# A change to a kernel

A Trainium2 kernel in raw Bass for eight cores. Each change is traced through the code before it is run; then its result is given, and at the end why.

## The inputs

From the reference program:

~~~python
D_MODEL = 1024
BATCH = 8
SEQ = 2048
DEPTH = 1
DEC_BATCH = 128
DEC_SEQ = 1
PAST_LEN = 16384
PAGE_SIZE = 128
PLE_DIM = 256
MIX_WIDTH = D_MODEL
GLA_HEADS = 4
GLA_WIDTH = MIX_WIDTH // 2
GLA_DV = GLA_WIDTH // GLA_HEADS
GLA_DK = GLA_DV // 2
GLA_RANK = 16
GLA_GATE_NORM = 16.0
GLA_CHUNK = 64
CONV_WIDTH = MIX_WIDTH - GLA_WIDTH
CONV_GROUPS = 8
CONV_K = 3
D_FF = ((8 * D_MODEL // 3 + 127) // 128) * 128
EPS = 1e-6
N_NORMS = 8
SPLIT_SIZES = (GLA_HEADS * GLA_DK, GLA_HEADS * GLA_DK, GLA_WIDTH, GLA_WIDTH, GLA_RANK, CONV_WIDTH, CONV_WIDTH, CONV_WIDTH)
IN_COLS = sum(SPLIT_SIZES)
kernel_name = "hymba_gla_shortconv_macaron_decoder_step"
def setup_inputs(seed: int = 0) -> dict:
    key = jax.random.key(seed)
    ks = jax.random.split(key, 24)
    nrm = lambda k, shape, scale: jax.random.normal(k, shape, jnp.float32) * scale
    D = D_MODEL
    return {
        "x_prompt": nrm(ks[0], (BATCH, SEQ, D), 1.0),
        "x_sample": nrm(ks[1], (DEC_BATCH, DEC_SEQ, D), 1.0),
        "state_gla": nrm(ks[2], (DEPTH, DEC_BATCH, GLA_HEADS, GLA_DK, GLA_DV), 1.0),
        "state_conv": nrm(ks[3], (DEPTH, DEC_BATCH, CONV_K - 1, CONV_WIDTH), 1.0),
        "p_prompt": nrm(ks[4], (DEPTH, BATCH, SEQ, PLE_DIM), 1.0),
        "p_sample": nrm(ks[5], (DEPTH, DEC_BATCH, DEC_SEQ, PLE_DIM), 1.0),
        "norm_g": 1.0 + nrm(ks[6], (DEPTH, N_NORMS, D), 0.05),
        "w_in": nrm(ks[7], (DEPTH, D, IN_COLS), D ** -0.5),
        "w_gate_up": nrm(ks[8], (DEPTH, GLA_RANK, GLA_HEADS * GLA_DK), GLA_RANK ** -0.5),
        "b_gate": nrm(ks[9], (DEPTH, GLA_HEADS * GLA_DK), 0.1),
        "gla_norm_g": 1.0 + nrm(ks[10], (DEPTH, GLA_DV), 0.05),
        "conv_w": nrm(ks[11], (DEPTH, CONV_K, CONV_WIDTH), CONV_K ** -0.5),
        "w_out": nrm(ks[12], (DEPTH, MIX_WIDTH, D), MIX_WIDTH ** -0.5),
        "ffn1_gate": nrm(ks[13], (DEPTH, D, D_FF), D ** -0.5),
        "ffn1_up": nrm(ks[14], (DEPTH, D, D_FF), D ** -0.5),
        "ffn1_down": nrm(ks[15], (DEPTH, D_FF, D), D_FF ** -0.5),
        "ffn2_gate": nrm(ks[16], (DEPTH, D, D_FF), D ** -0.5),
        "ffn2_up": nrm(ks[17], (DEPTH, D, D_FF), D ** -0.5),
        "ffn2_down": nrm(ks[18], (DEPTH, D_FF, D), D_FF ** -0.5),
        "w_ple_proj": nrm(ks[19], (DEPTH, PLE_DIM, D), PLE_DIM ** -0.5),
        "w_ple_gate": nrm(ks[20], (DEPTH, D, D), D ** -0.5),
    }
~~~

## The kernel

This version passes the check below. Parts that the changes do not touch are left out, as marked.

~~~python
import contextlib
import numpy as np
import concourse.bass as bass
import concourse.mybir as mybir
from concourse.bass_utils import run_bass_kernel_spmd
F32 = mybir.dt.float32
F32R = mybir.dt.float32r
AF = mybir.ActivationFunctionType
ALU = mybir.AluOpType
NCORES = 8
D = 1024
SEQ = 2048
NS = 16
DFF = 2816
NJ = DFF // 128
PLE = 256
EPS = 1e-6
NTOK = SEQ + NS
TILES = [344] * 6
AHEAD = 6.0
RUN = 20.0
NWS = 20
COMPUTE = ("pe", "act", "dve", "pool")
C_ID, C_MK, C_ONE, C_EPS = 0, 128, 256, 384
C_W = 392
C_OD, C_OV, C_UN, C_LN, C_NI = 0, 128, 256, 384, 512
CR_W = 640
class Ref:
    __slots__ = ("base", "lo", "hi", "ap")
    def __init__(self, base, lo, hi, ap):
        self.base, self.lo, self.hi, self.ap = base, lo, hi, ap
class Buf:
    def __init__(self, name, t, P, W):
        self.name, self.t, self.P, self.W = name, t, P, W
    def v(self, lo, hi, p0=0, p1=None, r=False, a=None, sl=None):
        p1 = self.P if p1 is None else p1
        ap = self.t[p0:p1, lo:hi]
        if r:
            ap = ap.bitcast(F32R)
        if a is not None:
            ap = ap.rearrange("p (a b) -> p a b", a=a)
            if sl is not None:
                ap = ap[:, :, sl[0]:sl[1]]
        return Ref(self.name, lo, hi, ap)
class Prog:
    def __init__(self, nc, stack):
        self.nc, self.stack = nc, stack
        self.streams = {e: [] for e in ("pe", "act", "dve", "pool", "sp")}
        self.seq = {e: 0 for e in COMPUTE}
        self.esem = {e: stack.enter_context(nc.semaphore("s_" + e)) for e in COMPUTE}
        self.dsem, self.dcount = {}, {}
        self.known = {e: {} for e in self.streams}
        self.recs = {}
# ... lines 54 to 56 left out
        self.free = {e: 0.0 for e in self.streams}
        self.link = 0.0
        self.table = None
    def sbuf(self, name, P, W):
        t = self.stack.enter_context(self.nc.sbuf_tensor("sb_" + name, [P, W], F32))
        return Buf(name, t, P, W)
    def psum(self, name):
        t = self.stack.enter_context(self.nc.psum_tensor("ps_" + name, [128, 512], F32))
        self.psum_names.add(name)
        return Buf(name, t, 128, 512)
    def _deps_read(self, r, deps, eng):
        ps = r.base in self.psum_names
        for rec in self.recs.get(r.base, []):
            if ps or (rec[0] < r.hi and r.lo < rec[1]):
                if rec[2] is not None:
                    deps.add(rec[2])
                if ps:
                    for k_, v_ in rec[3].items():
                        if not (k_[0] == "e" and k_[1] == eng):
                            deps.add((k_[0], k_[1], v_))
    def _deps_write(self, w, deps):
        ps = w.base in self.psum_names
        for rec in self.recs.get(w.base, []):
            if ps or (rec[0] < w.hi and w.lo < rec[1]):
                if rec[2] is not None:
                    deps.add(rec[2])
                for k_, v_ in rec[3].items():
                    deps.add((k_[0], k_[1], v_))
    def _reg_read(self, r, tok):
        covered = False
        for rec in self.recs.setdefault(r.base, []):
            if rec[0] < r.hi and r.lo < rec[1]:
                k_ = (tok[0], tok[1])
                rec[3][k_] = max(rec[3].get(k_, 0), tok[2])
                covered = True
        if not covered:
            self.recs[r.base].append([r.lo, r.hi, None, {(tok[0], tok[1]): tok[2]}])
    def _reg_write(self, w, tok):
        lst = self.recs.setdefault(w.base, [])
        lst[:] = [rec for rec in lst if not (w.lo <= rec[0] and rec[1] <= w.hi)]
        lst.append([w.lo, w.hi, tok, {}])
    def ready(self, eng, reads, writes):
        deps = set()
        for r in reads:
            self._deps_read(r, deps, eng)
        for w in writes:
            self._deps_write(w, deps)
        return max([self.done.get(d, 0.0) for d in deps if not (d[0] == "e" and d[1] == eng == "pe")] + [0.0]) + 0.1
    def op(self, eng, fn, reads=(), writes=(), dma=None, ndma=1, is_output=False, dur=None, table=None):
        deps = set()
        for r in reads:
            self._deps_read(r, deps, eng)
        for w in writes:
            self._deps_write(w, deps)
        if dma is None:
            self.seq[eng] += 1
            tok = ("e", eng, self.seq[eng])
        else:
            if dma not in self.dsem:
                self.dsem[dma] = self.stack.enter_context(self.nc.semaphore("d_" + dma))
# ... lines 117 to 144 left out
        for key, val in need.items():
# ... lines 146 to 154 left out
    def finish_waits(self, eng="sp"):
        need = {}
        for d in self.out_tokens:
            key = (d[0], d[1])
            need[key] = max(need.get(key, 0), d[2])
        self.streams[eng].append((sorted(need.items()), None, None, 0))
    def emit(self, block):
        prog = self
        def sem(key):
            return prog.esem[key[1]] if key[0] == "e" else prog.dsem[key[1]]
        def run(engname, e):
            for waits, fn, tok, ndma in prog.streams[engname]:
                for key, val in waits:
                    e.wait_ge(sem(key), val)
                if fn is None:
                    continue
                res = fn(e)
                if tok[0] == "e":
                    ins = res[-1] if isinstance(res, (list, tuple)) else res
                    ins.then_inc(prog.esem[tok[1]], 1)
                else:
                    lst = res if isinstance(res, (list, tuple)) else [res]
                    assert len(lst) == ndma
                    for ins in lst:
                        ins.then_inc(prog.dsem[tok[1]], 16)
        @block.tensor
        def _(e):
            run("pe", e)
        @block.scalar
        def _(e):
            run("act", e)
        @block.vector
        def _(e):
            run("dve", e)
        @block.gpsimd
        def _(e):
            run("pool", e)
        @block.sync
        def _(e):
            run("sp", e)
class Tile:
    def __init__(self, idx, t0, n, ns):
        self.idx, self.t0, self.n, self.ns = idx, t0, n, ns
        self.npr = n - ns
        self.chunks = []
        lo = 0
# ... lines 201 to 204 left out
        o = {}
        o["om"] = 0
        o["E"] = 8 * n
        o["kt"] = 10 * n
# ... lines 209 to 211 left out
        o["sp"] = 18 * n
        o["kz"] = 16 * n + max(512 * len(self.chunks), 2 * n + 256 * len(self.chunks))
        o["p"] = 8 * n
        self.o = o
        self.words = max(NJ * n, o["kz"] + 512)
class Stream:
    def __init__(self, name, h, xn, W, rs, rq, sq, sb):
        self.name, self.h, self.xn, self.W, self.rs, self.rq, self.sq, self.sb = name, h, xn, W, rs, rq, sq, sb
        self.wi = 0
        self.rT = None
        self.tasks = []
        self.pin = None
        self.uc = None
        self.rel = 0
        self.nsq = 0
        self.work = 0.0
        self.end = 0.0
        self.stage = 0
def build_program():
    nc = bass.Bass("TRN2", target_bir_lowering=False)
    def din(name, shape):
        return nc.dram_tensor(name, list(shape), F32, kind="ExternalInput").ap()
    def dout(name, shape):
        return nc.dram_tensor(name, list(shape), F32, kind="ExternalOutput").ap()
# ... lines 236 to 256 left out
    y_d = dout("y", (D, NTOK))
    glap_d = dout("gla_p", (2, 128, 128))
    convp_d = dout("conv_p", (2, 512))
    glas_d = dout("gla_s", (2, 128, NS * 128))
    convs_d = dout("conv_s", (NS, 1024))
    tiles = []
    t0 = 0
    for i, n in enumerate(TILES):
        tiles.append(Tile(i, t0, n, NS if i == len(TILES) - 1 else 0))
        t0 += n
    assert t0 == NTOK
    NMAX = max(TILES)
    WMAX = max(t.words for t in tiles)
    with contextlib.ExitStack() as stack:
        P = Prog(nc, stack)
        cst = P.sbuf("cst", 128, C_W)
        csr = P.sbuf("csr", 128, CR_W)
        ngl = P.sbuf("ngl", 128, 64)
        nglh = P.sbuf("nglh", 128, 64)
        sm = P.sbuf("sm", 128, 16)
        wgu = P.sbuf("wgu", 16, 256)
        bgb = P.sbuf("bgb", 128, 256)
        wrs = P.sbuf("wrs", 128, 128)
        Sst = P.sbuf("Sst", 128, 256)
        Sr = [P.sbuf(f"Sr{i}", 128, 256) for i in range(2)]
        carry = P.sbuf("carry", 128, 8)
        tas = [P.sbuf(f"ta{i}", 128, 512) for i in range(3)]
        tbs = [P.sbuf(f"tb{i}", 128, 512) for i in range(2)]
        ucxs = [P.sbuf(f"ucx{i}", 128, NMAX + 2) for i in range(2)]
        vts = P.sbuf("vts", NS, 512)
        scb = P.sbuf("scb", 128, 4 * 2 * NS)
        cso = P.sbuf("cso", 128, 4 * 2 * NS)
        banks = [P.psum(f"bank{i}") for i in range(8)]
        streams = []
        for i, nm in enumerate("AB"):
            streams.append(Stream(nm, P.sbuf("h" + nm, 128, 8 * NMAX), P.sbuf("xn" + nm, 128, 8 * NMAX),
                                  P.sbuf("W" + nm, 128, WMAX), P.sbuf("rs" + nm, 128, NMAX), P.sbuf("rq" + nm, 128, NMAX),
                                  P.sbuf("sq" + nm, 128, max(4 * NMAX, 1024)), banks[i]))
        for s_ in streams:
            s_.rT = P.sbuf("rT" + s_.name, 128, 4)
            s_.uc = ucxs[streams.index(s_)]
        RW = nc.sbuf_bytes_remaining // 4 - 16
        RW -= RW % 8
        WR = P.sbuf("wring", 128, RW)
        block = stack.enter_context(nc.Block())
        rot = {"bank": 0, "ta": 0, "tb": 0, "am": 0, "oq": 0, "uc": 0}
        def ring(key, items):
            t = items[rot[key] % len(items)]
            rot[key] += 1
            return t
        held = set()
        cur = [streams[0]]
        last = {}
        def nb(hold=False):
            b = min((b_ for b_ in banks[2:] if b_.name not in held), key=lambda b_: (P.ready("pe", [], [b_.v(0, 512)]), last.get(b_.name, 0)))
            rot["bank"] += 1
            last[b.name] = rot["bank"]
            if hold:
                held.add(b.name)
            return b
        def hold():
            while 6 - len(held) < 2:
                yield None
            return nb(True)
        def drop(b):
            held.discard(b.name)
        def ta():
            return ring("ta", tas)
        def tb():
            return ring("tb", tbs)
        def dma_in(eng, name, dst, src):
            P.op(eng, lambda e: e.dma_start(out=dst.ap, in_=src), writes=[dst], dma=name)
        def dma_out(name, dst_ap, src):
            P.op("sp", lambda e: e.dma_start(out=dst_ap, in_=src.ap), reads=[src], dma=name, is_output=True)
        def mms(groups, cover, extra=()):
            def fn(e):
                for out, pairs, first, last in groups:
                    n_ = len(pairs)
                    for i, (a, b) in enumerate(pairs):
                        ins = e.matmul(out.ap, a.ap, b.ap, start=(first and i == 0), stop=(last and i == n_ - 1))
                return ins
            rd = list(extra)
            for g in groups:
                for a, b in g[1]:
                    rd += [a, b]
            us = sum(max(0.06 if a.ap.shape[-1] <= 16 else 0.111, (g[0].hi - g[0].lo) * 0.456e-3) for g in groups for a, b in g[1])
            P.op("pe", fn, reads=rd, writes=[cover], dur=us)
            cur[0].work += us
        def mm(out, pairs, first=True, last=True):
            mms([(out, pairs, first, last)], out)
        def transposes(items, cover):
            def fn(e):
                for out, in_, idn in items:
                    ins = e.transpose(out.ap, in_.ap, idn.ap)
                return ins
            rd = []
            for _, i, d in items:
                rd += [i, d]
            P.op("pe", fn, reads=rd, writes=[cover], dur=0.25 * len(items))
        def act(out, in_, func, bias=None, scale=None):
            kw, rd = {}, [in_]
            for k, v in (("bias", bias), ("scale", scale)):
                if v is not None:
                    kw[k] = v.ap if isinstance(v, Ref) else v
                    if isinstance(v, Ref):
                        rd.append(v)
            table = "silu" if func in (AF.Silu, AF.Tanh) else "ln" if func in (AF.Ln, AF.Exp) else None
            P.op("act", lambda e: e.activation(out=out.ap, in_=in_.ap, func=func, **kw), reads=rd, writes=[out], table=table)
        def tt(out, in0, in1, op, eng="dve"):
            P.op(eng, lambda e: e.tensor_tensor(out=out.ap, in0=in0.ap, in1=in1.ap, op=op), reads=[in0, in1], writes=[out])
        def stt(out, in0, scalar, in1, op0, op1):
            sc = scalar.ap if isinstance(scalar, Ref) else scalar
            rd = [in0, in1] + ([scalar] if isinstance(scalar, Ref) else [])
            P.op("dve", lambda e: e.scalar_tensor_tensor(out=out.ap, in0=in0.ap, scalar=sc, in1=in1.ap, op0=op0, op1=op1),
                 reads=rd, writes=[out])
        def ts(out, in0, s1, s2, op0, op1):
            P.op("dve", lambda e: e.tensor_scalar(out=out.ap, in0=in0.ap, scalar1=s1, scalar2=s2, op0=op0, op1=op1),
                 reads=[in0], writes=[out])
        def cp(out, in_, eng="dve"):
            if eng == "act":
                act(out, in_, AF.Copy)
            else:
                P.op(eng, lambda e: e.tensor_copy(out=out.ap, in_=in_.ap), reads=[in_], writes=[out])
        def memset(ref, val=0.0, eng="dve"):
            P.op(eng, lambda e: e.memset(ref.ap, val), writes=[ref])
        ident = lambda k=128: cst.v(C_ID, C_ID + k, 0, k)
# ... lines 383 to 385 left out
        gvec = lambda g, c, half=False: (nglh if half else ngl).v(g * 8 + c, g * 8 + c + 1)
        def halves(d, blk):
            return [(d, blk, 0, 1024), (d, blk, 1024, 2048)]
        def ffn_w(f):
            o = []
            for j in range(NJ):
                o += [(fA_d[f], j, 1024, 2048), (fA_d[f], j, 0, 1024)]
            return o + [(fB_d[f], mh, 0, 1408) for mh in range(16)]
# ... lines 394 to 406 left out
        def ple_w():
            o = []
            for m2 in range(4):
                o += halves(wpg_d, m2) + [(wpp_d, m2, 0, 512)]
            return o
# ... lines 412 to 417 left out
        def pump(limit=None):
            freed = min(s.rel for s in streams)
            while wst["issued"] < len(order):
                i = wst["issued"]
                if i - freed >= NWS or (limit is not None and i >= limit):
                    return
                d, blk, w0, w1 = order[i]
                words = w1 - w0
                lo = wst["pos"]
                if lo + words > RW:
                    lo = 0
                if any(place[k][0] < lo + words and lo < place[k][1] for k in range(freed, i)):
                    return
                place.append((lo, lo + words))
                wst["pos"] = lo + words
                wst["issued"] += 1
                dst = WR.v(lo, lo + words, r=True)
                src = d[blk * 128:(blk + 1) * 128, w0:w1]
                P.op("pool", (lambda o, s: lambda e: e.dma_start(out=o.ap, in_=s))(dst, src), reads=gate0 if i == 2 else (), writes=[dst],
                     dma=f"ws{i % NWS}")
        def get(S, d, blk, w0=0):
            i = S.wi
            assert order[i][0] is d and order[i][1] == blk and order[i][2] == w0, (i, blk)
            while True:
                pump()
                if i < wst["issued"]:
                    break
                yield None
            S.wi += 1
            base, top = place[i]
            w = lambda lo, hi: WR.v(base + lo, base + hi, r=True)
            w.all = WR.v(base, top)
            return w
        def release(S):
            S.rel = S.wi if S.pin is None else min(S.wi, S.pin)
            pump()
        def later(S, eng, reads, fn):
            S.tasks.append((eng, reads, fn))
        def run_task(S):
            eng, reads, fn = S.tasks.pop(0)
            fn()
        def drain(S):
            while S.tasks:
                run_task(S)
        def xall(S, n):
            return S.xn.v(0, 8 * n)
        def hv(S, c, n):
            return S.h.v(c * n, (c + 1) * n)
        def xv(S, c, n, r=True):
            return S.xn.v(c * n, (c + 1) * n, r=r)
        def wv_(S, T, name, lo, hi, p0=0, p1=128, r=True, **kw):
            return S.W.v(T.o[name] + lo, T.o[name] + hi, p0, p1, r=r, **kw)
        def two(ref, n):
            return Ref(ref.base, ref.lo, ref.hi, ref.ap.rearrange("p (a b) -> p a b", a=2))
        def both(ref, n):
            return Ref(ref.base, ref.lo, ref.hi, ref.ap.unsqueeze(1).to_broadcast([128, 2, n]))
        def pe(reads, writes=(), hot=False):
            return ("pe", reads, writes, hot)
        def other(eng, reads, writes=()):
            return (eng, reads, writes, True)
        def nsq(S, n, pair=False):
            if pair:
                S.nsq += S.nsq % 2
            k = S.nsq % 4
            S.nsq += 2 if pair else 1
            return S.sq.v(k * n, (k + (2 if pair else 1)) * n, r=True)
        def half_of(q, n, k):
            return Ref(q.base, q.lo + k * n, q.lo + (k + 1) * n, q.ap[:, k * n:(k + 1) * n])
        def stat(S, q, n, first, last):
            mm(S.sb.v(0, n), [(csr.v(C_OD, C_OD + 128, r=True), q)], first, last)
        def rsq(S, n, dst, eps):
            t = ta().v(0, n)
            act(t, S.sb.v(0, n), AF.Ln, bias=eps)
            act(dst.v(0, n), t, AF.Exp, scale=-0.5)
        def flush(S, n, pend, seen, total, keep=0):
            while len(pend) > keep:
                q = pend.pop(0)
                stat(S, q, n, seen[0] == 0, seen[0] == total - 1)
                seen[0] += 1
        def boundary(S, T, pend, seen, total, gpre, eps):
            n = T.n
            if pend:
                yield pe(pend, hot=True)
                flush(S, n, pend, seen, total)
            rsq(S, n, S.rq, eps)
            nxt, cnt = [], [0]
            def add_pair(c):
                u = S.xn.v(c * n, (c + 2) * n, r=True)
                un = S.xn.v(c * n, (c + 2) * n)
                hp = S.h.v(c * n, (c + 2) * n)
                yield other("dve", [S.rq.v(0, n), un], [hp])
                tt(two(u, n), two(un, n), both(S.rq.v(0, n), n), ALU.mult)
                tt(hp, hp, un, ALU.add)
            yield from add_pair(0)
            for c in range(0, 8, 2):
                if c < 6:
                    yield from add_pair(c + 2)
                hp = S.h.v(c * n, (c + 2) * n)
                yield other("act", [hp])
                q = nsq(S, n, True)
                act(q, hp, AF.Square)
                for k in range(2):
                    act(xv(S, c + k, n), hv(S, c + k, n), AF.Identity, scale=gvec(gpre, c + k))
                nxt += [half_of(q, n, 0), half_of(q, n, 1)]
                if c >= 2:
                    yield pe(nxt[0:2], hot=True)
                    flush(S, n, nxt, cnt, 8, 2)
            yield pe(nxt, hot=True)
            flush(S, n, nxt, cnt, 8)
            rsq(S, n, S.rs, eps1)
        def evac(S, T, m, bank, g, half, pend):
            n = T.n
            q = nsq(S, n)
            act(q, bank.v(0, n), AF.Square)
            act(xv(S, m, n), bank.v(0, n), AF.Identity, scale=gvec(g, m, half))
            pend.append(q)
        def unit(S, w, n, lo, bank, hold=True):
            yield pe([xall(S, n), w.all], [bank.v(0, n)])
            mm(bank.v(0, n), [(w(lo + k * 128, lo + (k + 1) * 128), xv(S, k, n)) for k in range(8)])
        def enter_stage(S, n, products):
            S.stage += 1
            S.end = S.work + products * n * 0.456e-3
        def ffn(S, T, f, gpost, gnext):
            n = T.n
            hid = lambda j: S.W.v(j * n, (j + 1) * n, r=True)
            enter_stage(S, n, 16 * NJ + 176)
            for j in range(NJ):
                w = yield from get(S, fA_d[f], j, 1024)
                bu_ = yield from hold()
                yield from unit(S, w, n, 0, bu_)
                release(S)
                w = yield from get(S, fA_d[f], j, 0)
                bg_ = yield from hold()
                yield from unit(S, w, n, 0, bg_)
                release(S)
                def gated(j=j, bu_=bu_, bg_=bg_):
                    t = ta().v(0, n)
                    tt(t, bg_.v(0, n), S.rs.v(0, n), ALU.mult)
                    act(t, t, AF.Silu)
                    tt(hid(j), bu_.v(0, n), t, ALU.mult)
                    drop(bu_)
                    drop(bg_)
                later(S, "dve", [bg_.v(0, n), S.rs.v(0, n)], gated)
            pend, seen = [], [0]
            drain(S)
            for m in range(8):
                bk = yield from hold()
                for half in range(2):
                    if half:
                        drain(S)
                    w = yield from get(S, fB_d[f], 2 * m + half)
                    yield pe([S.W.v(half * 11 * n, (half + 1) * 11 * n), w.all] + (pend if half else []), [bk.v(0, n)])
# ... lines 570 to 574 left out
                def out(m=m, bk=bk):
                    evac(S, T, m, bk, gpost, True, pend)
                    drop(bk)
                    if m == 4:
                        t = ta().v(0, n)
                        act(t, S.rs.v(0, n), AF.Ln)
                        q = nsq(S, n)
                        act(q, t, AF.Exp, scale=-2.0, bias=lneps)
                        pend.append(q)
# ... lines 584 to 608 left out
        def conv_chunk(S, T, c):
            for k in range(3):
                yield from conv_unit(S, T, c, k)
# ... lines 612 to 633 left out
        def gla_norm(bo, w, osq_ref, eng="act"):
            bq = nb()
            mm(bq.v(0, w), [(csr.v(C_OV, C_OV + 128, r=True), osq_ref)])
            tl = ta().v(0, w)
            act(tl, bq.v(0, w), AF.Ln, bias=eps1)
            rsh = tb().v(0, w)
            act(rsh, tl, AF.Exp, scale=-0.5)
            t2 = ta()
            stt(t2.v(0, w), bo.v(0, w), sm.v(0, 1), rsh, ALU.mult, ALU.mult)
            return t2
        def mixer(S, T):
# ... lines 645 to 647 left out
            enter_stage(S, n, 256)
            secs = [(lo, hi, False) for lo, hi in T.chunks] + ([(npr, n, True)] if ns else [])
            for hh in range(2):
                q0 = 64 * (1 - hh)
# ... lines 652 to 655 left out
            mm(bk.v(0, n, 0, 16), [(wrs.v(c * 16, (c + 1) * 16, r=True), xv(S, c, n)) for c in range(8)])
            yield other("dve", [bk.v(0, n), S.rs.v(0, n)])
            tt(W.v(o["kz"], o["kz"] + n, 0, 16, r=True), bk.v(0, n, 0, 16), S.rs.v(0, n, 0, 16), ALU.mult)
            drop(bk)
            tt(S.rq.v(0, n), S.rs.v(0, n), S.rs.v(0, n), ALU.mult)
            for i in range(4):
                w = yield from get(S, wg_d, i // 2, (i % 2) * 1024)
                bk = yield from hold()
                yield from unit(S, w, n, 0, bk)
                release(S)
                def out(i=i, bk=bk):
                    t = ta().v(0, n)
                    tt(t, bk.v(0, n), S.rs.v(0, n), ALU.mult)
                    act(wv_(S, T, "om", i * n, (i + 1) * n), t, AF.Silu)
                    drop(bk)
                later(S, "dve", [bk.v(0, n), S.rs.v(0, n)], out)
            drain(S)
            bt = yield from hold()
            yield pe([S.rs.v(0, n), W.v(o["kz"], o["kz"] + n)], [bt.v(0, 512)])
            transposes([(bt.v(k * 128, (k + 1) * 128, 0, hi - lo), S.rs.v(lo, hi), ident()) for k, (lo, hi, smp) in enumerate(secs)],
                       bt.v(0, 512))
            for k, (lo, hi, smp) in enumerate(secs):
                cp(S.rT.v(k, k + 1, 0, hi - lo), bt.v(k * 128, k * 128 + 1, 0, hi - lo))
            drop(bt)
            sps = []
            for k, (lo, hi, smp) in enumerate(secs):
                c = hi - lo
                bk = nb()
                mm(bk.v(0, 256, 0, c), [(W.v(o["kz"] + lo, o["kz"] + hi, 0, 16, r=True), wgu.v(0, 256, r=True))])
                t = ta()
                tt(t.v(0, 256, 0, c), bk.v(0, 256, 0, c), bgb.v(0, 256, 0, c), ALU.add)
                act(t.v(0, 256, 0, c), t.v(0, 256, 0, c), AF.Exp, scale=-1.0)
# ... lines 688 to 737 left out
            def vrow(k, lo_, hi_, c):
                if secs[k][2]:
                    return vts.v(lo_, hi_, 0, c, r=True)
                return wv_(S, T, "vt", k * 512 + lo_, k * 512 + hi_, 0, c)
# ... lines 742 to 754 left out
            def kz_build(lo, hi):
                c = hi - lo
                bt = nb()
                transposes([(bt.v(pp * 128, (pp + 1) * 128, 0, c), wv_(S, T, "kt", pp * n + lo, pp * n + hi, r=False), ident()) for pp in range(2)],
                           bt.v(0, 256))
                dst = W.t[0:c, o["kz"]:o["kz"] + 512].bitcast(F32R).rearrange("p (a q d) -> p a q d", a=2, q=4)[:, :, 0:4:3, :]
                src = bt.t[0:c, 0:256].rearrange("p (a q d) -> p a q d", a=2, q=2)
                P.op("act", lambda e: e.activation(out=dst, in_=src, func=AF.Copy), reads=[bt.v(0, 256)],
                     writes=[W.v(o["kz"], o["kz"] + 512)])
# ... lines 764 to 838 left out
            def piece():
                for v in sg:
                    if v == "unit":
                        return True
                    yield v
                return False
# ... lines 845 to 890 left out
                def out(m=m, bk=bk):
                    evac(S, T, m, bk, 3, False, pend)
                    drop(bk)
# ... lines 894 to 896 left out
        def sample_gla(S, T, sgs, kz_build):
# ... lines 898 to 903 left out
            G = 2
            ng = NS // G
            def spread(g):
                for b in range(G):
                    lo = (g % 2) * 1024 + b * 512
                    act(S.xn.v(lo, lo + 512, 0, NS, r=True), vts.v(0, 512, 0, NS), AF.Copy, scale=cst.v(C_ID + g * G + b, C_ID + g * G + b + 1, 0, NS))
            def decay(g, pp):
                lo = (g % 4) * 256
                sg = sgs[pp * 2 + g // 4](lo, lo + 256)
                sn = Ref(sg.base, sg.lo, sg.hi, WR.t[:, sg.lo:sg.hi])
                ab = W.t[:, o["E"] + pp * n + npr + g * G:o["E"] + pp * n + npr + g * G + G].unsqueeze(2).to_broadcast([128, G, 128])
                P.op("dve", lambda e: e.tensor_tensor(out=sg.ap.rearrange("p (a b) -> p a b", a=G), in0=sn.ap.rearrange("p (a b) -> p a b", a=G), in1=ab, op=ALU.mult),
                     reads=[sn, W.v(o["E"], o["E"] + 2 * n)], writes=[sg])
                return sg, sn
            spread(0)
            for g in range(ng):
# ... lines 920 to 923 left out
                for pp in range(2):
# ... lines 925 to 934 left out
                    mm(bk.v(0, 256), prs)
                    yield other("dve", [bk.v(0, 256)])
                    tt(sg, sn, bk.v(0, 256), ALU.add)
                    drop(bk)
                    new.append((sg, sn))
                yield "unit"
                for pp in range(2):
                    sg, sn = new[pp]
                    yield pe([sn])
                    groups = []
                    for b in range(G):
                        bb = g * G + b
                        q2 = Ref(W.name, o["qtz"], o["qtz"] + 4 * n,
                                 W.t[:, o["qtz"]:o["qtz"] + 4 * n].bitcast(F32R).rearrange("p (a b) -> p a b", a=4)[:, 2 * pp:2 * pp + 2, npr + bb])
                        col = (pp * NS + bb) * 2
                        groups.append((bo.v(col, col + 2), [(WR.v(sg.lo + b * 128, sg.lo + (b + 1) * 128, r=True), q2)], True, True))
                    mms(groups, bo.v(0, 64))
                    dma_out("o_glas%d%d" % (pp, g % 2), glas_d[pp, :, g * 256:(g + 1) * 256], sn)
            S.pin = None
            oq = S.xn.v(0, 64, r=True)
            yield other("act", [bo.v(0, 64)], [oq])
            act(oq, bo.v(0, 64), AF.Square)
            yield "unit"
            yield pe([oq])
            t2 = gla_norm(bo, 64, oq)
            for hd in range(4):
                pp, hh = hd // 2, hd % 2
                src = t2.t[:, 0:64].rearrange("p (a b c) -> p a b c", a=2, b=NS)[:, pp, :, hh]
                P.op("dve", (lambda a_, b_, c_: lambda e: e.tensor_tensor(out=a_, in0=b_, in1=c_, op=ALU.mult))(
                    W.t[:, hd * n + npr:(hd + 1) * n].bitcast(F32R), W.t[:, hd * n + npr:(hd + 1) * n], src),
                    reads=[W.v(hd * n + npr, (hd + 1) * n), t2.v(0, 64)], writes=[W.v(hd * n + npr, (hd + 1) * n)])
        def load_p(S, T):
            for k2 in range(2):
                dma_in("pool", "pin%d%s" % (k2, S.name), wv_(S, T, "p", k2 * T.n, (k2 + 1) * T.n), p_d[k2 * 128:(k2 + 1) * 128, T.t0:T.t0 + T.n])
        stage_x = tbs + ucxs
        def x_src(T, c):
            return x_d[c * 128:(c + 1) * 128, T.t0:T.t0 + T.n]
        def load_h(S, T, c):
            dma_in("sp", "hin%d%s" % (c, S.name), hv(S, c, T.n), x_src(T, c))
        def load_s(T, c):
            t = stage_x[c % 4]
            dma_in("sp", "xs_" + t.name, t.v(0, T.n), x_src(T, c))
        def enter_chunk(S, T, c, nxt):
            n = T.n
            xr = stage_x[c % 4].v(0, n)
            act(xv(S, c, n), xr, AF.Identity, scale=gvec(0, c))
            q = nsq(S, n)
            act(q, xr, AF.Square)
            nxt.append(q)
            if c + 4 < 8:
                load_s(T, c + 4)
# ... lines 986 to 1001 left out
        def turn(S, T, pend, seen, N):
            n = T.n
            nxt, cnt = [], [0]
            yield pe(pend, hot=True)
            flush(S, n, pend, seen, 8)
            rsq(S, n, S.rq, eps4)
            if N is not None and owner[0] is not S:
                while owner[0] is not None:
                    yield None
                owner[0] = S
                for c in range(4):
                    load_s(N, c)
            for c in range(8):
                if N is not None:
                    yield other("act", [stage_x[c % 4].v(0, n)], [xv(S, c, n)])
                    enter_chunk(S, N, c, nxt)
                    if c >= 1:
                        yield pe([nxt[0]], hot=True)
                        flush(S, n, nxt, cnt, 8, 1)
                omr = lambda r: S.W.v(c * n, (c + 1) * n, r=r)
                yield other("dve", [S.rq.v(0, n), omr(False)])
                stt(omr(True), omr(False), gvec(7, c), S.rq.v(0, n), ALU.mult, ALU.mult)
                tt(hv(S, c, n), hv(S, c, n), omr(False), ALU.add)
                dma_out("oy%d%s" % (c, S.name), y_d[c * 128:(c + 1) * 128, T.t0:T.t0 + n], hv(S, c, n))
            if N is not None:
                owner[0] = None
                yield pe(nxt, hot=True)
                flush(S, n, nxt, cnt, 8)
                rsq(S, n, S.rs, eps1)
                for c in range(8):
                    load_h(S, N, c)
        def ple(S, T, N):
            n = T.n
            enter_stage(S, n, 80)
            pend, seen = [], [0]
            for m in range(8):
                if N is not None and owner[0] is None:
                    owner[0] = S
                    for c in range(4):
                        load_s(N, c)
                if m % 2 == 0:
                    ws = []
                    for q in range(2):
                        w = yield from get(S, wpg_d, m // 2, q * 1024)
                        ws.append(w)
                    wp_ = yield from get(S, wpp_d, m // 2)
                q = m % 2
                bg_ = yield from hold()
                bp_ = yield from hold()
                yield from unit(S, ws[q], n, 0, bg_)
                flush(S, n, pend, seen, 8, 2)
                yield pe([wp_.all, wv_(S, T, "p", 0, 2 * n)], [bp_.v(0, n)])
                mm(bp_.v(0, n), [(wp_((q * 2 + k) * 128, (q * 2 + k + 1) * 128), wv_(S, T, "p", k * n, (k + 1) * n)) for k in range(2)])
                if q == 1:
                    release(S)
                def out(m=m, bg_=bg_, bp_=bp_):
                    t = ta().v(0, n)
                    tt(t, bg_.v(0, n), S.rs.v(0, n), ALU.mult)
                    act(t, t, AF.Tanh, scale=0.5)
                    omr = lambda r: S.W.v(m * n, (m + 1) * n, r=r)
                    stt(omr(True), t, 1.0, bp_.v(0, n), ALU.add, ALU.mult)
                    drop(bg_)
                    drop(bp_)
                    sqr = nsq(S, n)
                    act(sqr, omr(False), AF.Square)
                    pend.append(sqr)
                later(S, "dve", [bg_.v(0, n), bp_.v(0, n), S.rs.v(0, n)], out)
            drain(S)
            yield from turn(S, T, pend, seen, N)
        def stream_prog(S, mine):
            yield from enter(S, mine[0])
            for k, T in enumerate(mine):
                yield from ffn(S, T, 0, 1, 2)
                yield from mixer(S, T)
                yield from ffn(S, T, 1, 5, 6)
                load_p(S, T)
                yield from ple(S, T, mine[k + 1] if k + 1 < len(mine) else None)
        dma_in("sp", "c_ngl", ngl.v(0, 64), ngl_d[:, :])
        for c in range(8):
            load_h(streams[0], tiles[0], c)
        dma_in("sp", "c_cst", cst.v(0, C_W), cst_d[:, :])
        dma_in("pool", "c_csr", csr.v(0, CR_W, r=True), csr_d[:, :])
# ... lines 1084 to 1092 left out
        asks = [None, None]
        alive = [True, True]
        def step(k):
            cur[0] = streams[k]
            try:
                asks[k] = next(progs[k])
            except StopIteration:
                alive[k] = False
                asks[k] = None
                streams[k].rel = len(order)
                pump()
        steps = 0
        while any(alive):
            for k in range(2):
                if alive[k] and asks[k] is None:
                    step(k)
            now = P.free["pe"]
            best = None
            for k in range(2):
                S = streams[k]
                if S.tasks:
                    eng, rd, fn = S.tasks[0]
                    r = max(P.ready(eng, rd, []), P.free[eng] - 0.3)
                    rank = (0, 0, r) if r <= now + 0.2 else (1, r, k)
                    if best is None or rank < best[0]:
                        best = (rank, k + 2)
                if not alive[k] or asks[k] is None or len(S.tasks) > 2:
                    continue
                eng, rd, wr, hot = asks[k]
                r = P.ready(eng, rd, wr)
                if eng != "pe":
                    r = max(r, P.free[eng] - 0.3)
                if r <= now + (0.2 if eng != "pe" else 0.0):
                    lead = streams[0].work - streams[1].work
                    if streams[0].stage != streams[1].stage:
                        want = k == 1
                    else:
                        want = (k == 0) == (lead < AHEAD or streams[0].end - streams[0].work < RUN)
                    rank = (0, 0 if eng != "pe" else 1 if hot else 2 if want else 3, r)
                else:
                    rank = (1, r, k)
                if best is None or rank < best[0]:
                    best = (rank, k)
            if best is None:
                steps += 1
                assert steps < 100000, "both streams wait"
                continue
            if best[1] > 1:
                run_task(streams[best[1] - 2])
                continue
            step(best[1])
            if steps == 0 and streams[0].wi == 1:
                steps = 1
                dma_in("sp", "c_sm", sm.v(0, 16), sm_d[:, :])
                dma_in("sp", "c_bg", bgb.v(0, 256), bg_d[:, :])
                dma_in("sp", "c_sc", scb.v(0, 4 * 2 * NS), sc_d[:, :])
                dma_in("pool", "c_wgu", wgu.v(0, 256, r=True), wgu_d[:, :])
                dma_in("pool", "c_wr", wrs.v(0, 128, r=True), wr_d[:, :])
        assert all(s.wi == len(order) for s in streams)
        P.finish_waits("sp")
        P.emit(block)
    return nc
def _chunks_km(w, cols):
    K = w.shape[0] // 128
    return np.ascontiguousarray(w[:, cols].reshape(K, 128, len(cols)).transpose(1, 0, 2))
def _prep_shared(inp):
    f32 = np.float32
# ... lines 1160 to 1196 left out
    def pair(w, c0a, c0b):
        return np.concatenate([_chunks_km(w, ar(c0a, c0a + 128)), _chunks_km(w, ar(c0b, c0b + 128))], axis=1).reshape(128, 2048)
    CB, CC, CH = 1552, 2064, 2576
# ... lines 1200 to 1210 left out
_NC_CACHE = {}
def kernel(**inputs):
# ... lines 1213 to 1227 left out
    R = res.results
# ... lines 1229 to 1237 left out
~~~

## The check

Each version is built for the chip and then run in the instruction-level simulator with its race detector on. The run must end, and the outputs must be finite and agree with the reference within bounds. A version can fail by a data race, a semaphore race, a deadlock, NaN or inf, wrong values, a read of memory that it has not written, or a refusal by the build. The simulator fills memory that was never written with NaN and refuses most reads of bytes that still belong to an earlier tile.

## Change 1, to the kernel above

~~~diff
--- before.py
+++ after.py
@@ -19,6 +19,7 @@
 TILES = [344] * 6
 AHEAD = 6.0
 RUN = 20.0
+URGE = 2.0
 NWS = 20
 COMPUTE = ("pe", "act", "dve", "pool")
 C_ID, C_MK, C_ONE, C_EPS = 0, 128, 256, 384
@@ -82,19 +83,29 @@
                     deps.add(rec[2])
                 for k_, v_ in rec[3].items():
                     deps.add((k_[0], k_[1], v_))
+    def _split(self, base, lo, hi):
+        out = []
+        for rec in self.recs.setdefault(base, []):
+            cuts = [rec[0]] + [x for x in (lo, hi) if rec[0] < x < rec[1]] + [rec[1]]
+            for p, q in zip(cuts[:-1], cuts[1:]):
+                out.append([p, q, rec[2], dict(rec[3])])
+        self.recs[base] = out
+        return out
     def _reg_read(self, r, tok):
-        covered = False
-        for rec in self.recs.setdefault(r.base, []):
+        k_ = (tok[0], tok[1])
+        at = r.lo
+        for rec in sorted(self._split(r.base, r.lo, r.hi), key=lambda x: x[0]):
             if rec[0] < r.hi and r.lo < rec[1]:
-                k_ = (tok[0], tok[1])
                 rec[3][k_] = max(rec[3].get(k_, 0), tok[2])
-                covered = True
-        if not covered:
-            self.recs[r.base].append([r.lo, r.hi, None, {(tok[0], tok[1]): tok[2]}])
+                if rec[0] > at:
+                    self.recs[r.base].append([at, rec[0], None, {k_: tok[2]}])
+                at = max(at, rec[1])
+        if at < r.hi:
+            self.recs[r.base].append([at, r.hi, None, {k_: tok[2]}])
     def _reg_write(self, w, tok):
-        lst = self.recs.setdefault(w.base, [])
-        lst[:] = [rec for rec in lst if not (w.lo <= rec[0] and rec[1] <= w.hi)]
+        lst = [rec for rec in self._split(w.base, w.lo, w.hi) if not (w.lo <= rec[0] and rec[1] <= w.hi)]
         lst.append([w.lo, w.hi, tok, {}])
+        self.recs[w.base] = lst
     def ready(self, eng, reads, writes):
         deps = set()
         for r in reads:
@@ -220,6 +231,9 @@
         self.wi = 0
         self.rT = None
         self.tasks = []
+        self.lazy = []
+        self.tg = None
+        self.ntg = 0
         self.pin = None
         self.uc = None
         self.rel = 0
@@ -280,7 +294,7 @@
         Sst = P.sbuf("Sst", 128, 256)
         Sr = [P.sbuf(f"Sr{i}", 128, 256) for i in range(2)]
         carry = P.sbuf("carry", 128, 8)
-        tas = [P.sbuf(f"ta{i}", 128, 512) for i in range(3)]
+        tas = [P.sbuf(f"ta{i}", 128, 512) for i in range(2)]
         tbs = [P.sbuf(f"tb{i}", 128, 512) for i in range(2)]
         ucxs = [P.sbuf(f"ucx{i}", 128, NMAX + 2) for i in range(2)]
         vts = P.sbuf("vts", NS, 512)
@@ -294,6 +308,7 @@
                                   P.sbuf("sq" + nm, 128, max(4 * NMAX, 1024)), banks[i]))
         for s_ in streams:
             s_.rT = P.sbuf("rT" + s_.name, 128, 4)
+            s_.tg = [P.sbuf("tg%d" % i + s_.name, 128, NMAX) for i in range(2)]
             s_.uc = ucxs[streams.index(s_)]
         RW = nc.sbuf_bytes_remaining // 4 - 16
         RW -= RW % 8
@@ -456,6 +471,9 @@
         def run_task(S):
             eng, reads, fn = S.tasks.pop(0)
             fn()
+        def run_lazy(S):
+            eng, reads, fn = S.lazy.pop(0)
+            fn()
         def drain(S):
             while S.tasks:
                 run_task(S)
@@ -473,8 +491,11 @@
             return Ref(ref.base, ref.lo, ref.hi, ref.ap.unsqueeze(1).to_broadcast([128, 2, n]))
         def pe(reads, writes=(), hot=False):
             return ("pe", reads, writes, hot)
-        def other(eng, reads, writes=()):
-            return (eng, reads, writes, True)
+        def other(eng, reads, writes=(), urge=0.0):
+            return (eng, reads, writes, urge)
+        def tgate(S, n):
+            S.ntg += 1
+            return S.tg[S.ntg % 2].v(0, n)
         def nsq(S, n, pair=False):
             if pair:
                 S.nsq += S.nsq % 2
@@ -501,19 +522,21 @@
                 flush(S, n, pend, seen, total)
             rsq(S, n, S.rq, eps)
             nxt, cnt = [], [0]
+            added = [False] * 8
             def add_pair(c):
                 u = S.xn.v(c * n, (c + 2) * n, r=True)
                 un = S.xn.v(c * n, (c + 2) * n)
                 hp = S.h.v(c * n, (c + 2) * n)
-                yield other("dve", [S.rq.v(0, n), un], [hp])
                 tt(two(u, n), two(un, n), both(S.rq.v(0, n), n), ALU.mult)
                 tt(hp, hp, un, ALU.add)
-            yield from add_pair(0)
+                added[c] = True
             for c in range(0, 8, 2):
-                if c < 6:
-                    yield from add_pair(c + 2)
+                later(S, "dve", [S.rq.v(0, n), S.xn.v(c * n, (c + 2) * n)], (lambda c_: lambda: add_pair(c_))(c))
+            for c in range(0, 8, 2):
+                while not added[c]:
+                    yield None
                 hp = S.h.v(c * n, (c + 2) * n)
-                yield other("act", [hp])
+                yield other("act", [hp], (), URGE)
                 q = nsq(S, n, True)
                 act(q, hp, AF.Square)
                 for k in range(2):
@@ -550,14 +573,18 @@
                 bg_ = yield from hold()
                 yield from unit(S, w, n, 0, bg_)
                 release(S)
-                def gated(j=j, bu_=bu_, bg_=bg_):
-                    t = ta().v(0, n)
+                t = tgate(S, n)
+                def gate(bg_=bg_, t=t):
                     tt(t, bg_.v(0, n), S.rs.v(0, n), ALU.mult)
                     act(t, t, AF.Silu)
+                    drop(bg_)
+                def gated(j=j, bu_=bu_, t=t):
+                    while S.lazy:
+                        run_lazy(S)
                     tt(hid(j), bu_.v(0, n), t, ALU.mult)
                     drop(bu_)
-                    drop(bg_)
-                later(S, "dve", [bg_.v(0, n), S.rs.v(0, n)], gated)
+                later(S, "dve", [bg_.v(0, n), S.rs.v(0, n)], gate)
+                later(S, "dve", [bu_.v(0, n), t], gated)
             pend, seen = [], [0]
             drain(S)
             for m in range(8):
@@ -664,7 +691,7 @@
                 yield from unit(S, w, n, 0, bk)
                 release(S)
                 def out(i=i, bk=bk):
-                    t = ta().v(0, n)
+                    t = tgate(S, n)
                     tt(t, bk.v(0, n), S.rs.v(0, n), ALU.mult)
                     act(wv_(S, T, "om", i * n, (i + 1) * n), t, AF.Silu)
                     drop(bk)
@@ -1018,18 +1045,22 @@
                     if c >= 1:
                         yield pe([nxt[0]], hot=True)
                         flush(S, n, nxt, cnt, 8, 1)
-                omr = lambda r: S.W.v(c * n, (c + 1) * n, r=r)
-                yield other("dve", [S.rq.v(0, n), omr(False)])
-                stt(omr(True), omr(False), gvec(7, c), S.rq.v(0, n), ALU.mult, ALU.mult)
-                tt(hv(S, c, n), hv(S, c, n), omr(False), ALU.add)
-                dma_out("oy%d%s" % (c, S.name), y_d[c * 128:(c + 1) * 128, T.t0:T.t0 + n], hv(S, c, n))
+                def leave(c=c):
+                    om = S.W.v(c * n, (c + 1) * n)
+                    stt(S.W.v(c * n, (c + 1) * n, r=True), om, gvec(7, c), S.rq.v(0, n), ALU.mult, ALU.mult)
+                    tt(hv(S, c, n), hv(S, c, n), om, ALU.add)
+                    dma_out("oy%d%s" % (c, S.name), y_d[c * 128:(c + 1) * 128, T.t0:T.t0 + n], hv(S, c, n))
+                    if N is not None:
+                        load_h(S, N, c)
+                S.lazy.append(("dve", [S.rq.v(0, n), S.W.v(c * n, (c + 1) * n)], leave))
             if N is not None:
                 owner[0] = None
                 yield pe(nxt, hot=True)
                 flush(S, n, nxt, cnt, 8)
                 rsq(S, n, S.rs, eps1)
-                for c in range(8):
-                    load_h(S, N, c)
+            else:
+                while S.lazy:
+                    yield None
         def ple(S, T, N):
             n = T.n
             enter_stage(S, n, 80)
@@ -1054,18 +1085,20 @@
                 mm(bp_.v(0, n), [(wp_((q * 2 + k) * 128, (q * 2 + k + 1) * 128), wv_(S, T, "p", k * n, (k + 1) * n)) for k in range(2)])
                 if q == 1:
                     release(S)
-                def out(m=m, bg_=bg_, bp_=bp_):
-                    t = ta().v(0, n)
+                t = tgate(S, n)
+                def gate(bg_=bg_, t=t):
                     tt(t, bg_.v(0, n), S.rs.v(0, n), ALU.mult)
                     act(t, t, AF.Tanh, scale=0.5)
+                    drop(bg_)
+                def out(m=m, bp_=bp_, t=t):
                     omr = lambda r: S.W.v(m * n, (m + 1) * n, r=r)
                     stt(omr(True), t, 1.0, bp_.v(0, n), ALU.add, ALU.mult)
-                    drop(bg_)
                     drop(bp_)
                     sqr = nsq(S, n)
                     act(sqr, omr(False), AF.Square)
                     pend.append(sqr)
-                later(S, "dve", [bg_.v(0, n), bp_.v(0, n), S.rs.v(0, n)], out)
+                later(S, "dve", [bg_.v(0, n), S.rs.v(0, n)], gate)
+                later(S, "dve", [bp_.v(0, n), t], out)
             drain(S)
             yield from turn(S, T, pend, seen, N)
         def stream_prog(S, mine):
@@ -1110,13 +1143,14 @@
             best = None
             for k in range(2):
                 S = streams[k]
-                if S.tasks:
-                    eng, rd, fn = S.tasks[0]
-                    r = max(P.ready(eng, rd, []), P.free[eng] - 0.3)
-                    rank = (0, 0, r) if r <= now + 0.2 else (1, r, k)
-                    if best is None or rank < best[0]:
-                        best = (rank, k + 2)
-                if not alive[k] or asks[k] is None or len(S.tasks) > 2:
+                for queue, code, urge in ((S.tasks, 2, 0.0), (S.lazy, 4, -URGE)):
+                    if queue:
+                        eng, rd, fn = queue[0]
+                        r = max(P.ready(eng, rd, []), P.free[eng] - 0.3)
+                        rank = (0, 0, r - urge) if r <= now + 0.2 else (1, r - urge, k)
+                        if best is None or rank < best[0]:
+                            best = (rank, k + code)
+                if not alive[k] or asks[k] is None or len(S.tasks) > 4:
                     continue
                 eng, rd, wr, hot = asks[k]
                 r = P.ready(eng, rd, wr)
@@ -1128,7 +1162,7 @@
                         want = k == 1
                     else:
                         want = (k == 0) == (lead < AHEAD or streams[0].end - streams[0].work < RUN)
-                    rank = (0, 0 if eng != "pe" else 1 if hot else 2 if want else 3, r)
+                    rank = (0, 0, r - hot) if eng != "pe" else (0, 1 if hot else 2 if want else 3, r)
                 else:
                     rank = (1, r, k)
                 if best is None or rank < best[0]:
@@ -1138,7 +1172,7 @@
                 assert steps < 100000, "both streams wait"
                 continue
             if best[1] > 1:
-                run_task(streams[best[1] - 2])
+                (run_task if best[1] < 4 else run_lazy)(streams[best[1] % 2])
                 continue
             step(best[1])
             if steps == 0 and streams[0].wi == 1:
~~~

### Trace

1. Hunks in order.
 - `URGE = 2.0`: a scheduling constant.
 - `_split`, `_reg_read`, `_reg_write`: records of reads and writes are cut at the edges of an access; every buffer and bank.
 - `Stream`: `lazy`, `tg`, `ntg`.
 - `tas` goes from 3 to 2 buffers of 512 words; `tg` adds 2 x 344 words per stream.
 - `run_lazy`, `other(..., urge)`, `tgate`.
 - `boundary`: `add_pair` becomes four tasks, with the flag list `added`.
 - `ffn`: `gated` is split into `gate` (drops `bg_`) and `gated` (runs the lazy list, drops `bu_`).
 - mixer gate `out`: `tgate` replaces `ta`.
 - `turn`: the update of `h`, the store and `load_h` move to lazy closures.
 - `ple`: split into `gate` and `out`.
 - Scheduler: lazy queues with codes 4 and 5, task limit 4, urge in the rank.

2. Record tracking. Take a record [0,1024] with writer t1, and a write [344,688]. `_split` gives [0,344], [344,688], [688,1024], each with t1 and its own copy of the readers. The filter removes the middle piece and the new record takes its place. A read [300,700] next marks [0,300] not at all, then [300,344], [344,688], [688,700]. For a read over a gap, `if rec[0] > at` adds a record for the hole and `at < r.hi` adds the tail. Pieces never overlap, so `at` moves upward. The appends go to `self.recs[r.base]` while the loop walks a sorted copy. Can a dependency be lost? A removed piece is covered by a write whose own `deps` held the old writer and readers, so a later access reaches them through that write. For PSUM, `if ps or` still visits every record of the bank, so bank ordering stays. No loss.

3. Space. `tas` gives back 512 words and `tg` takes 4 x 344 = 1376, a net 864 words. `RW` is taken from `nc.sbuf_bytes_remaining`, so the weight ring shrinks. From the printed buffers, about 37,756 of roughly 53,248 words are used, leaving about 15,470 words, or 15 blocks of 1024. The allocation fits. `pump` refuses a block whose words meet a block not yet freed, so a smaller ring delays the issue; it does not overwrite. The mixer's pin lines are partly left out; printed, the sample states use 1024-word pieces, indexed by `sgs[pp * 2 + g // 4]`, four in all. Fifteen blocks leave room beyond those four.

4. Two `ta` buffers. In `gla_norm`, `tl = ta()` is read by the second activation before `t2 = ta()` is used, and `t2` is the other buffer. In `sample_gla` the four multiplies on `t2` follow with no yield. `rsq` takes one and uses it at once; so does `out` at `m == 4`. The gate paths no longer draw from this ring. Other users stand in left-out mixer lines (688 to 737 and around 764 to 838), which cannot be judged. Printed uses are satisfied by two.

5. `tgate` with two buffers, chosen when the unit is issued and written when the task runs. For j=0 the buffer is tg1, for j=1 tg0, for j=2 tg1 again. Can gate(2) overwrite tg1 before gated(0) reads it? `S.tasks.pop(0)` is first in, first out: gate(0), gated(0), gate(1), gated(1), gate(2). So gated(0) is issued first, and the write in gate(2) takes a dependency on that read. At j=21 the order is the same, and `drain(S)` empties the queue. The mixer's `out` takes its buffer when it runs and reads it at once. In `ple`, out(m) likewise precedes gate(m+2). Every read has the `tt` of the same closure pair before it, so no unwritten bytes are read.

6. Banks. `gate` drops `bg_` after issuing the only read; `gated` drops `bu_` after its read. `nb` may then hand out the bank, and the matmul's `_deps_write` waits on that read. `gated` reads `bu_` and `t`, one PSUM and one SBUF tensor, as before. `hold` waits while fewer than two banks are free, so a bank taken through it makes at most 5 held and leaves `min` a candidate. A stream waiting in `hold` yields None; tasks are ranked whether or not the stream has an ask, so they still run and drop banks.

7. `boundary`. `rsq` issues the write of `rq`, then four tasks are queued. The loop waits on `added[c]` before squaring `hp` and writing `xv`. Does the write of `xn` chunk c come before `add_pair(c)` reads it? No: `added[c]` is set at the end of the closure. `add_pair(2)` may run before or after the activation on chunk 0; the chunks are disjoint. The lambda binds `c_`. Pair squares use slots 0-1, 2-3, and `flush(..., 2)` retires the older pair before the next reuses it, as before.

8. Lazy `leave`. It reads `W` [c*n,(c+1)*n], `rq` and `h`, stores `h`, then loads the next tile's `h`. What overwrites `W` first? In the next `ffn`, `hid(0)` in `gated`, and it begins `while S.lazy: run_lazy(S)`. `rq` is next written in `boundary`, after that drain. `h` is next read in `add_pair`, also after it, so `load_h` has been issued. `enter_chunk` writes `xn`, which `leave` does not touch. The new `load_h` writes bytes that the `oy` DMA reads; its write dependency is that DMA's token. The Trainium skill's DMA page says that a queue does not order two DMAs and that the completion semaphore does; the token gives that wait. With N None, `while S.lazy: yield None` keeps the stream alive until the store of chunk 7 is issued, so the output tokens are complete. `c=c` is bound, and all tiles have n=344.

9. Can the changed queues form a cycle? Each `op` depends only on operations recorded earlier, and each engine emits in that order. On `sp`, `hin` waits for `oy`, which waits for DVE work issued earlier; later `load_s` entries only wait behind. No cycle. Scheduler codes: 2,3 go to `run_task`, 4,5 to `run_lazy`, and `best[1] % 2` gives 0,1 in both. `hot` is a bool or a float, and `r - hot` is legal.

10. Squares in `ple`. `nsq` has 4 slots; `flush(..., 2)` keeps two. Earlier, a waiting out(m) held two banks, so only out(m-1) could wait at unit m: 2 + 2 = 4 slots. Now out(m-2) may hold one bank while m-1 and m hold two each, 5 in all, with 3 tasks, below the limit. If out(m-2), out(m-1), out(m) all ran before the flush in unit m+1, five squares would share four slots and one would be summed wrongly.

11. Is that reached? Out(m-2) must be late through unit m (about 1.6 us per m on PE), then all three must run before the flush in unit m+1; after m = 7 `drain(S)` runs all that are left. A ready task ranks `(0, 0, r)` ahead of any PE ask, so out(m-2) is normally issued during unit m-1; and unit m+1 becomes ready before Tanh of m has ended, unless PE serves the other stream for long. In `ple` stages the remaining work, 80 x 344 x 0.456e-3 = 12.5 us, is below `RUN`, so stream A is wanted while stages match, and B once A has moved on. A backlog followed by a long hold-off is not excluded, but the ranking works against it.

12. Weighing. Ordering, first writers and space close. The riskiest new access is the lazy read of `W` and reload of `h`, closed by `while S.lazy: run_lazy(S)` in `gated`. The remaining risks are the square slots in `ple`, which would give wrong values on an unlucky schedule, and the two-buffer `ta` ring in left-out lines. The forecast is a pass.

Verdict before the run: it passes the check (chance of passing: 75 in 100).

### Result

The version failed with a semaphore race.

~~~text
SemaphoreRace: SP (I-18356) increments semaphore 172:d_o_glas00 from 32 to 48 and is not ordered after Pool (I-17884)'s wait for it >= 32, which can be met by SP (I-18340) (incremented it to 16), SP (I-18348) (incremented it to 32) and also by SP (I-18348) (incremented it to 32) and this update: on hardware the wait may pass after either.
~~~

## Trying a fix

`"o_glas%d%d" % (pp, g % 2)` gives the stores of g=0, 2, 4, 6 with pp=0 one semaphore, `d_o_glas00`. SP I-18340 (g=0) brings it to 16, I-18348 (g=2) to 32, I-18356 (g=4) to 48. Pool I-17884 waits for 32, likely a weight load over `sgs[0]`, which serves g=0 to 3. The g=4 store reads `sgs[1]` and is ordered after neither that wait nor the counted increments, so it can stand in for an unfinished store. Formerly `_reg_write` kept partly covered records whole; their shared readers likely ordered these stores. `_split` in change 1 removes that accidental order. Each of these stores can be given its own count: naming by `g` does this for all four shared names without restoring false dependencies.

~~~diff
--- before.py
+++ after.py
@@ -977,5 +977,5 @@
                         groups.append((bo.v(col, col + 2), [(WR.v(sg.lo + b * 128, sg.lo + (b + 1) * 128, r=True), q2)], True, True))
                     mms(groups, bo.v(0, 64))
-                    dma_out("o_glas%d%d" % (pp, g % 2), glas_d[pp, :, g * 256:(g + 1) * 256], sn)
+                    dma_out("o_glas%d%d" % (pp, g), glas_d[pp, :, g * 256:(g + 1) * 256], sn)
             S.pin = None
             oq = S.xn.v(0, 64, r=True)
~~~

Sixteen stores get sixteen semaphores, each raised once to 16, so no other store can satisfy a wait. Twelve semaphores are added; the printed names leave room for them. Buffers and recorded data dependencies stay the same. A reused semaphore in left-out lines may have relied on the same coarse records, and the square slots in `ple` may still give wrong values under an unlucky schedule. A pass is more likely than not. Chance of passing: 77 in 100.

The patched version passed the check.

The pass confirms that separate semaphores remove the reported race; the patched version was not run on a chip. It cures the fault, adds no wait between the stores and gives up twelve more semaphores, one of the sixteen for each store. "removes that accidental order" is said flatly but rests on a guess at earlier ring records and left-out lines: no run separates `_split` from the smaller ring. Shared readers could also raise the count that a later load waits for.

## Why change 1 failed

The rule is in the Trainium skill's DMA page: with two DMAs in flight on one semaphore, early engine increments of the later can fill the earlier one's count. So on a chip the load may overwrite words still being stored. Likely protection before: an old record straddling both blocks (ffn loads 1408-word pieces) raised the load's wait to 64, after which nothing increments.

The trace in hindsight. Step 2 asked only "Can a dependency be lost?" and ended "No loss." It did not ask whether a possibly smaller count is still a safe wait on a semaphore that several stores share.

Step 3 quoted `sgs[pp * 2 + g // 4]` but did not go on to the store of that block's words. Its "it does not overwrite" was false: `pump` checks only that a block has been released, and what keeps the load off words still being stored is a semaphore wait, which here could pass early. No step visited `"o_glas%d%d" % (pp, g % 2)`. Listing the four stores of one name against their counts and splitting them by `g // 4` shows a wait for half the total with the other half still to come.

Step 8's "the token gives that wait" holds for `oy`, where the next store of the same name follows the reload of `h`. It is not a general rule. Step 12's "Ordering, first writers and space close" was therefore false as to ordering.

The sum in step 3 recounts correctly: 37,756 words used. The square-slot doubt of steps 10 and 11 stands in lines that the patched version leaves alone; whether another schedule reaches it is not shown.

To carry over. When dependency tracking is made more exact, list every DMA semaphore that carries several transfers and check, for each wait, that every increment it does not count is ordered after that wait or after the increments that it counts. Over-wide waits may have been hiding that sharing.
